# A change to a kernel

A Trainium2 kernel in Tile. Each change is traced through the code before it is run; then its result is given, and at the end why.

## The inputs

From the reference program:

~~~python
D_MODEL = 1024
BATCH = 1
SEQ = 1024
DEPTH = 1
D_MIX = D_MODEL
ATTN_WIDTH = D_MIX // 2
HEAD_DIM = 64
N_HEADS = ATTN_WIDTH // HEAD_DIM
CONV_WIDTH = D_MIX - ATTN_WIDTH
CONV_GROUPS = CONV_WIDTH // HEAD_DIM
CONV_K = 31
D_IN = 3 * ATTN_WIDTH + N_HEADS + 2 * CONV_WIDTH
D_FF = int(math.ceil((8 * D_MODEL / 3) / 256) * 256)
Q_BLOCK = 128
N_MOD = 6
EPS = 1e-6
kernel_name = "fox_conformer_hymba_adaln_trunk"
_drawn_inputs = setup_inputs
def setup_inputs(seed: int = 0) -> dict:
    key = jax.random.key(seed)
    ks = jax.random.split(key, 24)
    f32 = jnp.float32
    L, D = DEPTH, D_MODEL
    def nrm(k, shape, s):
        return jax.random.normal(k, shape, f32) * s
    x = jax.random.normal(ks[0], (BATCH, SEQ, D), f32)
    c = jax.random.normal(ks[1], (BATCH, D), f32)
    w_in = jnp.concatenate([
        nrm(ks[2], (L, D, 3 * ATTN_WIDTH), D ** -0.5),
        nrm(ks[3], (L, D, N_HEADS), 0.5 * D ** -0.5),
        nrm(ks[4], (L, D, 2 * CONV_WIDTH), D ** -0.5),
    ], axis=-1)
    b_f = 2.5 + 0.5 * jax.random.normal(ks[5], (L, N_HEADS), f32)
    conv_w = nrm(ks[6], (L, CONV_K, CONV_WIDTH), CONV_K ** -0.5)
    conv_b = nrm(ks[7], (L, CONV_WIDTH), 0.01)
    conv_ln_g = 1.0 + nrm(ks[8], (L, CONV_WIDTH), 0.05)
    conv_ln_b = nrm(ks[9], (L, CONV_WIDTH), 0.01)
    w_o = nrm(ks[10], (L, D_MIX, D), D_MIX ** -0.5)
    w_ffn_in = nrm(ks[11], (L, D, 2 * D_FF), D ** -0.5)
    w_ffn_out = nrm(ks[12], (L, D_FF, D), D_FF ** -0.5)
    mix_pre_g = 1.0 + nrm(ks[13], (L, D), 0.05)
    mix_post_g = 1.0 + nrm(ks[14], (L, D), 0.05)
    ffn_pre_g = 1.0 + nrm(ks[15], (L, D), 0.05)
    ffn_post_g = 1.0 + nrm(ks[16], (L, D), 0.05)
    ada_w = nrm(ks[17], (L, D, N_MOD * D), 0.5 * D ** -0.5)
    ada_b = nrm(ks[18], (L, N_MOD * D), 0.01)
    return {"x": x, "c": c, "w_in": w_in, "b_f": b_f, "conv_w": conv_w, "conv_b": conv_b,
            "conv_ln_g": conv_ln_g, "conv_ln_b": conv_ln_b, "w_o": w_o,
            "w_ffn_in": w_ffn_in, "w_ffn_out": w_ffn_out,
            "mix_pre_g": mix_pre_g, "mix_post_g": mix_post_g,
            "ffn_pre_g": ffn_pre_g, "ffn_post_g": ffn_post_g,
            "ada_w": ada_w, "ada_b": ada_b}
def setup_inputs(seed=0):
    import zlib
    import numpy as np
    out = dict(_drawn_inputs(seed))
    spreads = {}
    factors = {'conv_b': 8.0,
     'conv_ln_g': 3.939,
     'conv_ln_b': 34.732,
     'mix_pre_g': 3.01,
     'mix_post_g': 3.767,
     'ffn_pre_g': 2.845,
     'ffn_post_g': 4.234,
     'ada_b': 3.682}
    for name, (base, spread) in spreads.items():
        noise = np.random.default_rng([zlib.crc32(name.encode()), seed]).standard_normal(out[name].shape)
        drawn = base * np.exp(spread * noise) if base else spread * noise
        out[name] = __import__('jax').numpy.asarray(drawn.astype(out[name].dtype))
    for name, factor in factors.items():
        out[name] = (out[name] * factor).astype(out[name].dtype)
    return out
~~~

## The kernel

This version passes the check below. Parts that the changes do not touch are left out, as marked.

~~~python
from contextlib import ExitStack
import concourse.bass as bass
import concourse.tile as tile
from concourse import mybir
from concourse.masks import make_identity
from concourse._compat import with_exitstack
F32 = mybir.dt.float32
F32R = mybir.dt.float32r
BF16 = mybir.dt.bfloat16
AF = mybir.ActivationFunctionType
ALU = mybir.AluOpType
PSUM = bass.MemoryType.PSUM
DRAM = bass.MemoryType.DRAM
P = 128
S = 1024
D = 1024
NK = D // P
NT = S // P
# ... lines 19 to 21 left out
CK = 31
PAD = CK - 1
DFF = 2816
NF = DFF // P
# ... lines 26 to 39 left out
):
    nc = tc.nc
    xd = x[0]
    outd = out[0]
    w_in_v = w_in[0].rearrange("(a p) n -> p a n", p=P)
    w_o_v = w_o[0].rearrange("(a p) n -> p a n", p=P)
    w1_v = w_ffn_in[0].rearrange("(a p) n -> p a n", p=P)
    w2_v = w_ffn_out[0].rearrange("(a p) n -> p a n", p=P)
    ada_v = ada_w[0].rearrange("(a p) n -> p a n", p=P)
    def pool(name, bufs=1, side=None, space=None):
        kw = {}
        if space is not None:
            kw["space"] = space
        if side is not None:
            kw["side"] = side
        es = ExitStack()
        p = es.enter_context(tc.tile_pool(name=name, bufs=bufs, reuse_waits="tile", **kw))
        return p, es
    dram = ctx.enter_context(tc.tile_pool(name="dram", bufs=1, space=DRAM))
    mixC = dram.tile([D - AW, S], F32, name="mixC")
    mixA = dram.tile([2, AW, S], F32, name="mixA")
    ncum_d = dram.tile([NH, S], F32, name="ncum_d")
# ... lines 62 to 67 stand in the diff
    make_identity(nc, ident)
    identr = cst.tile([P, P], F32R, name="identr")
    nc.vector.tensor_copy(identr, ident)
    maskr = cst.tile([P, P], F32R, name="maskr")
    onesf = cst.tile([P, P], F32, name="onesf")
    nc.vector.memset(onesf, 1.0)
    nhalf = cst.tile([P, 8], F32, name="nhalf")
    nc.vector.memset(nhalf, -0.5)
    g1b = cst.tile([P, D], F32, name="g1b")
    HF = [slice(0, 512), slice(512, 1024)]
    NV = 76
    C_MP, C_AB, C_FP, C_CB, C_LG, C_LB = 0, 8, 56, 64, 68, 72
    bfb = cst.tile([P, NH], F32, name="bfb")
    cw = cst.tile([P, 4, CK], F32, name="cw")
    cwn = cst.tile([P, 4, CK // 2], F32, name="cwn")
    cbn = cst.tile([P, 4], F32, name="cbn")
    vT = cst.tile([P, NV], F32, name="vT")
    ab1 = cst.tile([P, 48], F32, name="ab1")
    cact = cst.tile([P, NK], F32, name="cact")
    psT, psT_es = pool("psT", 1, space=PSUM)
# ... lines 88 to 115 left out
    def rows(r0, n, src):
        d = vrows[r0 : r0 + n, :] if r0 < C_FP else vrows2[r0 - C_FP : r0 - C_FP + n, :]
        (nc.gpsimd if 0 else nc.scalar).dma_start(d, src[0].rearrange("(r q) -> r q", q=P))
# ... lines 119 to 134 left out
    def conv_turn():
# ... lines 136 to 142 left out
        nc.vector.scalar_tensor_tensor(
            cwn, cw[:, :, 0 : CK - 1 : 2], -1.0, cw[:, :, 1::2], ALU.mult, ALU.subtract)
        nc.vector.tensor_scalar(cbn, vT[:, C_CB : C_CB + 4], -2.0, 0.0, ALU.mult, ALU.add)
# ... lines 146 to 148 left out
    def rstd_of(dst, src, n):
        nc.gpsimd.tensor_scalar(dst, src, 1.0 / n, EPS, ALU.mult, ALU.add)
        nc.gpsimd.tensor_tensor(dst, dst, nhalf[:, : dst.shape[-1]], ALU.pow)
    xts = {}
    def x_load(t):
        xt = xts[t] = stp.tile([P, D], F32, tag="xt", name="xt", bufs=3)
        nc.sync.dma_start(xt, xd[t * P : (t + 1) * P, :])
        jk = stp.tile([P, D], BF16, tag="jk", name="jk", bufs=1)
        nc.scalar.activation(jk, xt, AF.Square, accum_out=ss[:, t : t + 1])
        rstd_of(rstd[:, t : t + 1], ss[:, t : t + 1], D)
    def x_scale(t):
        xt = xts.pop(t)
        if str(t) in '124':
            nc.scalar.activation(xhat[:, t, :], xt, AF.Copy, scale=rstd[:, t : t + 1])
        else:
            nc.gpsimd.tensor_scalar(xhat[:, t, :], xt, rstd[:, t : t + 1], 0.0, ALU.mult, ALU.add)
    def ada_acc(w, acc, run=None):
        run = acc if run is None else run
        nc.vector.tensor_scalar_mul(run, w[:, 0], cact[:, 0:1])
        for a in range(1, NK):
            nc.vector.scalar_tensor_tensor(
                run if a < NK - 1 else acc, w[:, a], cact[:, a : a + 1], run, ALU.mult, ALU.add)
    acol = cst.tile([P, 2, NK], F32, name="acol")
    bcol = cst.tile([P, 2, NK], F32, name="bcol")
    def ada_sc(dst, src, m, j, pre0):
        nc.vector.scalar_tensor_tensor(
            dst, src, ab1[:, m * 8 + j : m * 8 + j + 1], vT[:, pre0 + j : pre0 + j + 1], ALU.add, ALU.mult)
    def ada_sh(dst, src, m, j):
        nc.vector.tensor_tensor(dst, src, vT[:, C_AB + m * 8 + j : C_AB + m * 8 + j + 1], ALU.add)
# ... lines 178 to 183 left out
    def ada_sum(j):
        w, npe, na = aw[j], int('40100000'[j]), int('22212111'[j])
        acc = stp.tile([P, 2, 2, P], F32, tag="adac", name="adac", bufs=2)
        run = psI.tile([P, 512], F32, tag="cs", name="arun", bufs=2).rearrange("p (z m n) -> p z m n", z=2, m=2)
        aacc[j] = acc, na
        for a in range(npe, NK):
# ... lines 190 to 193 left out
            else:
                nc.vector.scalar_tensor_tensor(
                    d if a + na < NK else acc[:, z], w[:, a], cact[:, a : a + 1], d, ALU.mult, ALU.add)
    def ada_turn(j):
        acc, na = aacc.pop(j)
        w, npe = aw.pop(j), int('40100000'[j])
        pt = psI.tile([P, 512], F32, tag="cs", name="pada", bufs=2)
        for m in range(2):
            ops = [(w[:, a, m, :], cact[:, a : a + 1]) for a in range(npe)] + [
                (acc[:, z, m], onesf[:, 0:1]) for z in range(na)]
            for z, (st, mv) in enumerate(ops):
                nc.tensor.matmul(pt[:, m : m + 1], st, mv, start=z == 0, stop=z == len(ops) - 1)
        ada_sc(acol[:, 0, j : j + 1], pt[:, 1:2], 1, j, C_MP)
        ada_sh(bcol[:, 0, j : j + 1], pt[:, 0:1], 0, j)
    def ada_cols(pl, accs, engs):
# ... lines 209 to 217 left out
        for i in range(2 * NK):
            load(i + LP2)
            acc, wi = accs[i], w.pop(i)
            if engs[i] == "D":
                ada_acc(wi, acc)
            else:
# ... lines 224 to 226 left out
                else:
                    nc.gpsimd.tensor_tensor(
                        wi, wi, cact.unsqueeze(2).broadcast_to([P, NK, P]), ALU.mult)
# ... lines 230 to 233 left out
                nc.gpsimd.tensor_tensor(acc, wi[:, 0], wi[:, 1], ALU.add)
            yield
    def ada_cols_end(accs, pt):
# ... lines 237 to 240 left out
        nc.vector.tensor_tensor(ac, ac, vT[:, C_FP : C_FP + NK], ALU.mult)
        nc.vector.tensor_tensor(bc, pt[:, NK : 2 * NK], vT[:, C_AB + 3 * NK : C_AB + 4 * NK], ALU.add)
    def ada_row(pl, m, gvec, dst, n, bank):
        for h in range(D // n):
            w = pl.tile([P, NK, n], F32, tag="adaw", name="adawr", bufs=2)
            c0 = m * D + h * n
            nc.sync.dma_start(w, ada_v[:, :, c0 : c0 + n])
            br = pl.tile([P, 2, n], F32, tag="adab", name="adab", bufs=1)
            nc.sync.dma_start(br[:, 0], ada_b[0:1, c0 : c0 + n].broadcast_to([P, n]))
            nc.sync.dma_start(br[:, 1], gvec[0:1, h * n : (h + 1) * n].broadcast_to([P, n]))
            yield
            acc = pl.tile([P, n], F32, tag="adac", name="adacr", bufs=2)
            ada_acc(w, acc, bank("adar")[:, :n])
            yield
            pt = bank("padar")
            nc.tensor.matmul(pt[:, :n], onesf, acc, start=True, stop=True)
            d = dst[:, h * n : (h + 1) * n]
            nc.vector.tensor_tensor(d, pt[:, :n], br[:, 0], ALU.add)
            nc.vector.tensor_tensor(d, d, br[:, 1], ALU.mult)
    WT = 4 * 264
    def split(raw, hi, lo, eng):
        nc.scalar.copy(hi, raw)
        eng.tensor_tensor(lo, raw, hi.bitcast(F32), ALU.subtract)
    def wload(src, a, n, eng, pl=None):
        if pl is None:
            raw = wst.tile([P, WT], F32, tag="raw", name="raw", bufs=2)
            hi = wst.tile([P, WT], F32R, tag="whi", name="whi", bufs=2)
            lo = wst.tile([P, WT], F32R, tag="wlo", name="wlo", bufs=2)
        else:
            raw, hi, lo = [
                pl.tile([P, a * n], dt, name=nm) for nm, dt in (("raw1", F32), ("whi1", F32R), ("wlo1", F32R))]
        nc.sync.dma_start(raw[:, : a * n].rearrange("p (a n) -> p a n", n=n), src)
        split(raw[:, : a * n], hi[:, : a * n], lo[:, : a * n], eng)
# ... lines 274 to 279 left out
    def rcopy(dst, src):
        nc.sync.dma_start(dst.bitcast(F32) if dst.dtype == F32R else dst,
                          src.bitcast(F32) if src.dtype == F32R else src)
    def wcol(col0):
        return wload(w_in_v[:, :, col0 : col0 + P], NK, P, WENG)
    def projmm(w, h):
        wh, wl = w
        pt = gbank("mm")
        for a in range(NK):
            mm3(pt, wh[:, a], wl[:, a], hTh[:, a, HF[h]], hTl[:, a, HF[h]], a == 0, a == NK - 1)
        return pt
    def pump(n):
        for _ in range(min(n, len(pool_work))):
            pool_work.pop(0)()
# ... lines 294 to 297 left out
    def proj(col0, use, nxt=None):
        ahead(col0, lambda: wcol(col0))
        w = ready.pop(col0)
# ... lines 301 to 315 left out
    POOL_UNITS = [(int(z[0]), int(z[1])) for z in "00,01,11".split(",")]
    pool_work = []
    def conv_sig(sgs, pgate):
        sg = cvp.tile([P, 512], F32, tag="sg", name="sg", bufs=2)
        nc.scalar.activation(sg, pgate, AF.Sigmoid)
        sgs.append(sg)
    def conv_glu(u, h, pval, sg):
        nc.vector.tensor_tensor(u[:, PAD + h * 512 : PAD + (h + 1) * 512], pval, sg, ALU.mult)
# ... lines 324 to 330 left out
    def conv_unit(cb, h, u, eng, put):
        acc = cvp.tile([P, 512], F32, tag=f"ca{cb}{h}", name="cacc", bufs=1)
        cacc[cb, h] = acc
        ps = psI.tile([P, 512], F32, tag="cs", name="csum", bufs=2) if eng is nc.vector else None
        def tap(j):
            def f():
                w = cw[:, cb, j : j + 1]
                us = u[:, h * 512 + j : h * 512 + j + 512]
                if j == 0:
                    eng.tensor_scalar(
                        acc if ps is None else ps, us, w, vT[:, C_CB + cb : C_CB + cb + 1], ALU.mult, ALU.add)
                elif eng is nc.vector:
                    eng.scalar_tensor_tensor(ps if j < CK - 1 else acc, us, w, ps, ALU.mult, ALU.add)
                else:
                    tmp = cvp.tile([P, 512], F32, tag="ctmp", name="ctmp", bufs=2)
                    if 1:
                        nc.scalar.activation(tmp, us, AF.Copy, scale=w)
                    else:
                        eng.tensor_scalar(tmp, us, w, 0.0, ALU.mult, ALU.add)
                    eng.tensor_tensor(acc, acc, tmp, ALU.add)
# ... lines 351 to 353 left out
    def conv_pair(cb, u):
        acc = cvp.tile([P, S], F32, tag=f"cq{cb}", name="cacc", bufs=1)
        for h in range(2):
            cacc[cb, h] = acc[:, HF[h]]
        N, M = S // 2, CK // 2
        pa, pb = [psI.tile([P, 512], F32, tag="cs", name="csum", bufs=2) for _ in range(2)]
        sm = cvp.tile([P, N + M - 1], F32, tag="csm", name="csm", bufs=1)
        bias = vT[:, C_CB + cb : C_CB + cb + 1]
        w = lambda j: cw[:, cb, j : j + 1]
        at = lambda j, n=N: u[:, j : j + 2 * n - 1 : 2]
        v = nc.vector
        later(v.tensor_scalar, pa, at(0), w(0), bias, ALU.mult, ALU.add)
        for j in range(2, CK, 2):
            later(v.scalar_tensor_tensor, pa, at(j), w(j), pa, ALU.mult, ALU.add)
        later(v.tensor_scalar, pb, at(1), w(1), 0.0, ALU.mult, ALU.add)
        for j in range(3, CK, 2):
            later(v.scalar_tensor_tensor, pb if j < CK - 2 else acc[:, 0::2], at(j), w(j), pb, ALU.mult, ALU.add)
        later(v.tensor_tensor, sm, at(1, N + M - 1), at(2, N + M - 1), ALU.add)
        pb = pb[:, : N - 1]
        later(v.scalar_tensor_tensor, pb, pa[:, 1:], cbn[:, cb : cb + 1], acc[:, 0 : S - 2 : 2], ALU.add, ALU.add)
        later(v.tensor_tensor, acc[:, 0::2], pa, acc[:, 0::2], ALU.add)
        for i in range(M):
            later(v.scalar_tensor_tensor, pb, sm[:, i : i + N - 1], cwn[:, cb, i : i + 1], pb, ALU.mult, ALU.add)
        later(v.scalar_tensor_tensor, acc[:, 1 : S - 1 : 2], sm[:, M : M + N - 1], w(CK - 1), pb, ALU.mult, ALU.subtract)
        jk = cvp.tile([P, CK], F32, tag="cjk", name="cjk", bufs=1)
        later(lambda: v.tensor_tensor_reduce(
            out=jk, in0=u[:, S - 1 : S - 1 + CK], in1=cw[:, cb, :], scale=1.0, scalar=bias,
            op0=ALU.mult, op1=ALU.add, accum_out=acc[:, S - 1 : S]))
    def conv_taps(cb, u):
        if cb >= 2:
            return conv_pair(cb, u)
        for h in range(2):
            if (cb, h) in POOL_UNITS:
                conv_unit(cb, h, u, nc.gpsimd, pool_work.append)
# ... lines 388 to 390 left out
        with tc.high_priority(offset=-2000):
# ... lines 392 to 395 left out
    def g_load(i):
        col0 = (CG0, CV0)[i]
        graw[i] = wst.tile([P, WT], F32, tag="raw", name="raw", bufs=2)
        nc.sync.dma_start(graw[i][:, :D].rearrange("p (a n) -> p a n", n=P), w_in_v[:, :, col0 : col0 + P])
    def g_split(i):
        raw = graw.pop(i)
        hi = wst.tile([P, WT], F32R, tag="whi", name="whi", bufs=2)
        lo = wst.tile([P, WT], F32R, tag="wlo", name="wlo", bufs=2)
        split(raw[:, :D], hi[:, :D], lo[:, :D], nc.gpsimd if str(i) in '8' else nc.vector)
# ... lines 405 to 407 left out
        pt = tps[a, h] = tbank("ptx")
# ... lines 409 to 412 left out
    def h_scale(a, h):
        h32 = h32s[a, h] = stp.tile([P, 512], F32, tag="h32", name="h32", bufs=3)
        nc.scalar.activation(
            h32, tps.pop((a, h)), AF.Identity, bias=bcol[:, 0, a : a + 1], scale=acol[:, 0, a : a + 1])
    def h_split(a, h):
        split(h32s.pop((a, h)), hTh[:, a, HF[h]], hTl[:, a, HF[h]], nc.gpsimd)
    def h_mm(a, h):
        for i in range(NG):
            wh, wl = g0[i]
            mm3(pg[i][h], wh[:, a], wl[:, a], hTh[:, a, HF[h]], hTl[:, a, HF[h]], a == 0, a == NK - 1)
# ... lines 423 to 425 left out
    with tc.manual_schedule(engines={k for k, v in {
            mybir.EngineType.PE: "P", mybir.EngineType.DVE: "V", mybir.EngineType.Activation: "A", mybir.EngineType.Pool: "G", mybir.EngineType.SP: "S"}.items() if v in "PVAGS"}):
# ... lines 428 to 440 left out
    ms_es = ExitStack()
    if 1:
        ms_es.enter_context(tc.manual_schedule(engines={mybir.EngineType.Pool, mybir.EngineType.Activation}))
    col = lambda c0: (c0, lambda: wcol(c0))
    def vw(g, z):
        n = 256 + (0 if g else NH)
        def f():
            if z == 0:
                raw = wst.tile([P, WT], F32, tag="raw", name="raw", bufs=2)
                hi = wst.tile([P, WT], F32R, tag="whi", name="whi", bufs=2)
                lo = wst.tile([P, WT], F32R, tag="wlo", name="wlo", bufs=2)
            else:
                raw, hi, lo = [vxp.tile([P, 4 * n], dt, name=f"{nm}{g}")
                               for nm, dt in (("vraw", F32), ("vhi", F32R), ("vlo", F32R))]
            v = lambda t: t[:, : 4 * n].rearrange("p (a n) -> p a n", n=n)
            nc.sync.dma_start(v(raw)[:, :, :256], w_in_v[:, 4 * z : 4 * z + 4, V0 + g * 256 : V0 + (g + 1) * 256])
            if g == 0:
                nc.sync.dma_start(v(raw)[:, :, 256:], w_in_v[:, 4 * z : 4 * z + 4, F0 : F0 + NH])
            split(raw[:, : 4 * n], hi[:, : 4 * n], lo[:, : 4 * n], WENG)
            return v(hi), v(lo)
# ... lines 461 to 471 left out
    for _ in ada_row(adp, 2, mix_post_g, g1b, 512, tbank):
# ... lines 473 to 508 left out
    for g in range(2):
# ... lines 510 to 515 left out
        for t in range(NT):
# ... lines 517 to 523 left out
            for a in range(NK):
                wh, wl = ws[a // 4]
                ts_ = slice(t * P, (t + 1) * P)
# ... lines 527 to 538 left out
    A, B = slice(0, HD), slice(HD, P)
# ... lines 540 to 551 left out
    def kq(pr, after=lambda: None):
# ... lines 553 to 583 left out
    def kq_back(hd):
        pr, e = divmod(hd, 2)
        k2, q2, q3 = heads[hd] = [kq_tile(g, hd) for g in ("k2", "q2", "q3")]
        d = qk_d[pr]
        cs = slice(0, S)
# ... lines 589 to 592 left out
    def conv_norm(t):
        pt = (tbank if 0 else gbank)("ptl")
# ... lines 595 to 597 left out
        bs = lnp.tile([P, 6], F32, tag="bs", name="bs")
# ... lines 599 to 616 left out
    eng = {mybir.EngineType.PE: "P", mybir.EngineType.DVE: "V", mybir.EngineType.Activation: "A", mybir.EngineType.Pool: "G"}
# ... lines 618 to 625 left out
        for _ in range(n):
# ... lines 627 to 635 left out
    for pr in range(1, 2):
# ... lines 637 to 644 left out
        for _ in range(LS):
# ... lines 646 to 659 left out
    def nck0_tile():
        nck0.append(wst.tile([P, WT], F32, tag="raw", name="raw", bufs=2)[:, :S])
        return nck0[0]
    ms_es.close()
    ms_es.enter_context(tc.manual_schedule(engines={k for k, v in eng.items() if v in "AG"}))
    for pr in range(2, 4):
# ... lines 666 to 668 left out
    for _ in ada2:
# ... lines 670 to 697 left out
    class Unit:
# ... lines 699 to 702 left out
        def chunks(self):
# ... lines 704 to 706 left out
            for i in (2 * j, 2 * j + 1):
                W = (i + 1) * P
                qs = slice(i * P, (i + 1) * P)
# ... lines 710 to 713 left out
                for z in range(nch):
                    c0 = z * 512
# ... lines 716 to 732 left out
                    def exp(pm=pm, nm=nm, W=W, nch=nch):
                        nc.scalar.activation(
                            pm[:, :W], pm[:, :W], AF.Exp, bias=nm[:, nch - 1 : nch], scale=-1.0,
                            accum_out=nm[:, 2:3])
# ... lines 737 to 748 left out
        def out(self):
            hd, j, pv = self.hd, self.j, self.pv
            ao = atp.tile([P, 256], F32, tag="ao", name="ao", bufs=2)
# ... lines 752 to 758 left out
    class Group:
# ... lines 760 to 762 left out
        def transposes(self):
# ... lines 764 to 776 left out
            self.cols = slice(P if self.diag else 0, 512)
        def high(self):
            nc.scalar.copy(self.hl[0][:, self.cols], self.pt[:, self.cols])
        def low(self):
            cs = self.cols
            nc.vector.tensor_tensor(
                self.hl[1][:, cs], self.pt[:, cs], self.hl[0][:, cs].bitcast(F32), ALU.subtract)
        def products(self):
            u = self.u
            nb = 2 * u.j + 2
            for bb in range(2):
                b = self.b0 + bb
                st = vv[:, b, u.hd].rearrange("p two d -> p (two d)")
                c0 = 256 * (1 - bb if self.diag else bb)
                for z in range(2):
                    nc.tensor.matmul(
                        u.pv[:, :256], st, self.hl[z][:, c0 : c0 + 256],
# ... lines 794 to 799 left out
    def w_o_work():
        tags = "raw,whi,wlo".split(",")
        raws = []
        def load(i):
            if i < NK:
                n, c = divmod(i, NK // 2)
                raws.append(wst.tile([P, WT], F32, tag=tags[i % len(tags)], name="raw", bufs=2)[:, :D].rearrange("p (a n) -> p a n", n=512))
                (nc.sync, nc.scalar, nc.gpsimd)[2].dma_start(raws[i], w_o_v[:, 2 * c : 2 * c + 2, HF[n]])
        for i in range(1):
            load(i)
        for i in range(NK):
            n, c = divmod(i, NK // 2)
            load(i + 1)
            for z in range(2):
                yield
                split(raws[i][:, z], woh[:, 2 * c + z, HF[n]], wol[:, 2 * c + z, HF[n]], nc.vector)
    def head_load(hd):
# ... lines 817 to 820 left out
        if hd == 1:
            heads[1].append(kq_tile("q3", 1))
            q_place(heads[1][2], 1, qk_d[0, 3], slice(0, S))
# ... lines 824 to 838 left out
    ms_es = ExitStack()
    ms_es.enter_context(tc.manual_schedule(engines={k for k, v in eng.items() if v in "P"}))
# ... lines 841 to 843 left out
    pend = []
    defer = []
    PO, LP = 0, 2
    def pv_step():
        if len(pend) >= LP or (pend and g is None):
            p = pend.pop(0)
            p.products()
            if p.end:
                defer.append(p.u.out())
# ... lines 853 to 858 left out
    while True:
# ... lines 860 to 869 left out
        while nsc < want:
# ... lines 871 to 876 left out
            run.append(c)
# ... lines 878 to 886 left out
        for c in run:
            if c[2] is not None:
                c[2]()
                defer.append(c[3])
# ... lines 891 to 895 left out
        if s > 0 and g is None and not pend:
            break
        if g is not None:
            pend.append(g)
# ... lines 900 to 902 left out
    ms_es.close()
# ... lines 904 to 910 left out
    g2b = g2p.tile([P, D], F32, name="g2b")
# ... lines 912 to 920 left out
    (b11, b12), (b21, b22) = bf
    def b_split(i, src):
        for a in range(4):
            split(src[:, a], bop[i][0][:, a], bop[i][1][:, a], nc.vector)
    def h2_t(xt, t):
        hh, cs = t // 4, slice(t % 4 * P, (t % 4 + 1) * P)
        for z in range(2):
# ... lines 928 to 931 left out
            for c in range(4):
                a = 4 * z + c
                dst, src = bf[z][hh][:, c, cs], pt[:, c * P : (c + 1) * P]
                sc, sh = acol[:, 1, a : a + 1], bcol[:, 1, a : a + 1]
                if t >= 7 and c % 2:
                    nc.vector.tensor_scalar(dst, src, sc, sh, ALU.mult, ALU.add)
                else:
                    nc.scalar.activation(dst, src, AF.Identity, bias=sh, scale=sc)
    def h2_sums(t):
        cs = slice(t % 4 * P, (t % 4 + 1) * P)
        e = nc.vector if str(t) in "67" else nc.gpsimd
        e.tensor_tensor(b1[:, :, cs], b11[:, :, cs], b22[:, :, cs], ALU.add)
        e.tensor_tensor(b21[:, :, cs], b21[:, :, cs], b22[:, :, cs], ALU.add)
        e = nc.vector if str(t) in "6" else nc.gpsimd
        e.tensor_tensor(b11[:, :, cs], b11[:, :, cs], b12[:, :, cs], ALU.add)
        e.tensor_tensor(b12[:, :, cs], b12[:, :, cs], b22[:, :, cs], ALU.subtract)
    yp, yp_es = pool("yp", 2)
    def fw_load(f):
        raws = []
        for c0 in (f * P, DFF + f * P):
            raw = wst.tile([P, WT], F32, tag="raw", name="raw", bufs=2)
            nc.sync.dma_start(raw[:, :D].rearrange("p (a n) -> p a n", n=P), w1_v[:, :, c0 : c0 + P])
            raws.append(raw)
# ... lines 955 to 962 left out
    def fw_operands(blk, ids):
        hi, lo = fw_tile("h", ids), fw_tile("l", ids)
        sm = None
        if any(len(AOPS[i]) == 3 for i in ids):
            sm = fwp["s"].tile([P, 1024], F32, tag="sm", name="sm", bufs=fwp["n"])
        srcs = []
        for z, i in enumerate(ids):
            o = AOPS[i]
            if len(o) == 3:
                d = sm[:, z * 512 : (z + 1) * 512]
                nc.gpsimd.tensor_tensor(d, blk[o[0]], blk[o[2]], o[1])
                srcs.append(d)
            else:
                srcs.append(blk[o[0]])
        if len(ids) == 2 and all(len(AOPS[i]) == 3 for i in ids):
            split(sm, hi, lo, nc.vector)
        else:
            for z in range(len(ids)):
                zs = slice(z * 512, (z + 1) * 512)
                split(srcs[z], hi[:, zs], lo[:, zs], nc.vector)
        return {i: (hi[:, z * 512 : (z + 1) * 512], lo[:, z * 512 : (z + 1) * 512]) for z, i in enumerate(ids)}
# ... lines 984 to 991 left out
    def early(f):
        u = fw0.tile([P, 1024], F32, tag="sm", name="u_e", bufs=1)
        hi, lo = [fw0.tile([P, 1024], F32R, name=f"e{z}{f}") for z in "hl"]
        nc.sync.dma_start(
            u.rearrange("p (a n) -> p a n", n=P), w1_v[:, :, DFF + f * P : DFF + (f + 1) * P])
        for z in (1, 0):
            zs = slice(z * 512, (z + 1) * 512)
            if z == 0:
                nc.gpsimd.tensor_tensor(u[:, zs], u[:, zs], u[:, 512:], ALU.add)
            split(u[:, zs], hi[:, zs], lo[:, zs], nc.vector)
        return {i: (hi[:, zs], lo[:, zs]) for i, zs in ((2, slice(0, 512)), (4, slice(512, 1024)))}
    def product(i, w):
        pt = psB.tile([P, 512], F32, tag="mm", name="mm", bufs=6)
        for a in range(4):
            cs = slice(a * P, (a + 1) * P)
            mm3(pt, w[0][:, cs], w[1][:, cs], bop[i][0][:, a], bop[i][1][:, a], a == 0, a == 3)
# ... lines 1008 to 1011 left out
    ss2 = cst.tile([P, NT, 4], F32, name="ss2")
    ss3 = cst.tile([P, 2], F32, name="ss3")
    def h2_tile(t, xt):
        h2_t(xt, t)
        if t == 3:
            with tc.high_priority(offset=-100):
                b_split(2, b11)
                for a in range(4):
                    nc.gpsimd.tensor_tensor(b1[:, a], b21[:, a], b11[:, a], ALU.subtract)
                b_split(4, b1)
        elif t > 3:
            h2_sums(t)
    def mix_load(t):
        ts_ = slice(t * P, (t + 1) * P)
        raw = wst.tile([P, WT], F32, tag="raw", name="raw", bufs=2)
        hi = wst.tile([P, WT], F32R, tag="whi", name="whi", bufs=2)
        lo = wst.tile([P, WT], F32R, tag="wlo", name="wlo", bufs=2)
        v = lambda t: t[:, :D].rearrange("p (a n) -> p a n", n=P)
        ml = wst.tile([P, WT], F32, tag="raw", name="raw", bufs=2)[:, :512].rearrange("p (a n) -> p a n", n=P)
        nc.sync.dma_start(ml, mixA_v[1, :, :, ts_])
        nc.sync.dma_start(v(raw)[:, :4], mixA_v[0, :, :, ts_])
        nc.sync.dma_start(v(raw)[:, 4:], mixC_v[:, :, ts_])
        (nc.vector if t in [int(z) for z in "0"] else nc.gpsimd).tensor_tensor(v(raw)[:, :4], v(raw)[:, :4], ml, ALU.add)
        split(raw[:, :D], hi[:, :D], lo[:, :D], WENG)
# ... lines 1036 to 1039 left out
    for t in range(NT):
# ... lines 1041 to 1043 left out
        mh, ml = mx.pop(t) if t in mx else mix_load(t)
# ... lines 1045 to 1050 left out
        for n in range(2):
            py = pys[n]
            for a in range(NK):
                if t == 0 and n == 1:
                    next(wo, None)
                mm3(py, mh[:, a], ml[:, a], woh[:, a, HF[n]], wol[:, a, HF[n]], a == 0, a == NK - 1)
            nc.scalar.activation(yt[:, HF[n]], py, AF.Square, accum_out=ss2[:, t, n : n + 1])
        nc.vector.tensor_tensor(ss2[:, t, 2:3], ss2[:, t, 0:1], ss2[:, t, 1:2], ALU.add)
        rstd_of(ss2[:, t, 3:4], ss2[:, t, 2:3], D)
        for n in range(2):
            nc.vector.scalar_tensor_tensor(
                yt[:, HF[n]], pys[n], ss2[:, t, 3:4], g1b[:, HF[n]], ALU.mult, ALU.mult)
        nc.vector.tensor_tensor(yt, yt, xt, ALU.add)
        nc.sync.dma_start(x1_d[t * P : (t + 1) * P, :], yt)
        nc.scalar.activation(xt, yt, AF.Square, accum_out=ss[:, t : t + 1])
        rstd_of(rstd[:, t : t + 1], ss[:, t : t + 1], D)
        (nc.vector if t == 7 else nc.gpsimd).tensor_scalar(xt, yt, rstd[:, t : t + 1], 0.0, ALU.mult, ALU.add)
        done.append((t, xt))
        if len(done) > 1:
            h2_tile(*done.pop(0))
# ... lines 1071 to 1075 left out
    for f in range(NE):
        ps = []
        for i in (2, 4):
            ps.append(product(i, ew[f][i]))
            if (f, i) == ((0, 2), (0, 4), (1, 2), (1, 4))[2]:
                h2_tile(*done.pop(0))
        first.append(ps)
    blk = fw_load(0)
    ws = {}
    with tc.high_priority(offset=-60):
        for ids in GROUPS[1:3]:
            ws.update(fw_operands(blk, ids))
    for i, src in ((5, b22), (1, b1), (7, b21)):
        b_split(i, src)
# ... lines 1090 to 1096 left out
    add, sub = ALU.add, ALU.subtract
    tt = nc.vector.tensor_tensor
    def sums24(f, m, m4):
        m2, u0, p = [fwe.tile([P, 512], F32, tag=g, name=g, bufs=2) for g in ("m2", "u0", "p")]
        nc.scalar.copy(m2, m)
        tt(u0, m4, m2, add)
        if f < NE:
            nc.scalar.copy(p, m4)
            m4 = p
        return m2, u0, p, m4
    firsts = [sums24(f, *first[f]) for f in range(NE)]
    for i, src in ((3, b12), (6, b11)):
        b_split(i, src)
    bfp_es.close()
    fw, fw_es = pool("fw", 1)
    def ft(name, bufs=1):
        return fw.tile([P, 512], F32, tag=name, name=name, bufs=bufs)
    row2 = ada_row(fw, 5, ffn_post_g, g2b, 128, tbank)
    fwp.update(l=fw, s=fw, n=2)
    for _ in range(2):
        fw.tile([P, 1024], F32, tag="sm", name="sm", bufs=2)
# ... lines 1118 to 1134 stand in the diff
            m = product(2, cur[2])
            m2, u0, p, m4 = sums24(f, m, product(4, cur[4]))
        m5, y = ft("m5"), ft("y")
        g0, g1, u1 = ft("g0"), ft("g1"), ft("u1", 2)
        if f + 1 < NF:
            ws = fw_all(f + 1)
        if f + 1 == NF:
            pre = [out_operands(k) for k in range(2)]
        m = product(5, cur[5])
        nc.scalar.copy(m5, m)
        tt(p, m4, m5, sub)
        m = product(1, cur[1])
        tt(g0, m, p, add)
        tt(y, m, m2, sub)
        m = product(7, cur[7])
        tt(g0, m, g0, add)
        m = product(3, cur[3])
        tt(g1, m, m5, add)
        tt(y, m, y, add)
        m = product(6, cur[6])
        tt(u1, m, y, add)
        for h, (g, u) in enumerate(((g0, u0), (g1, u1))):
# ... lines 1157 to 1162 stand in the diff
        pass
    fw_es.close()
    fwe_es.close()
    h2r_es.close()
    fwr_es.close()
    h2q_es.close()
# ... lines 1169 to 1251 stand in the diff
        return x1
# ... lines 1253 to 1260 stand in the diff
    def finish(t, ys, x1):
        for n in range(2):
# ... lines 1263 to 1399 stand in the diff
        qs, ms_ = slice(q * 256, (q + 1) * 256), slice(512 + q * 256, 768 + q * 256)
# ... lines 1401 to 1419 stand in the diff
    g2p_es.close()
    psC_es.close()
_INS = ["x", "c", "w_in", "b_f", "conv_w", "conv_b", "conv_ln_g", "conv_ln_b", "w_o",
        "w_ffn_in", "w_ffn_out", "mix_pre_g", "mix_post_g", "ffn_pre_g", "ffn_post_g",
        "ada_w", "ada_b"]
_OUTS = [((1, 1024, 1024), "float32")]
def kernel(**inputs):
    import numpy as _np
    import concourse.bacc as _bacc
    import concourse.tile as _tile
    from concourse import mybir as _mybir
    from concourse.bass_utils import run_bass_kernel_spmd as _run
    nc = _bacc.Bacc("TRN2", target_bir_lowering=False, num_devices=1, dynamic_dma_scratch_size=1024)
    arrays, args = {}, []
    for name in _INS:
        a = _np.ascontiguousarray(inputs[name])
        arrays[f"in_{name}_dram"] = a
        args.append(nc.dram_tensor(f"in_{name}_dram", a.shape, _mybir.dt.from_np(a.dtype), kind="ExternalInput").ap())
    for i, (shape, dtype) in enumerate(_OUTS):
        dt = _mybir.dt.from_np(_np.dtype(dtype))
        args.append(nc.dram_tensor(f"out_{i}_dram", shape, dt, kind="ExternalOutput").ap())
# ... lines 1441 to 1443 left out
    got = tuple(r.results[0][f"out_{i}_dram"] for i in range(len(_OUTS)))
    return got[0]
~~~

## The check

Each version is built for the chip and then run in the instruction-level simulator with its race detector on. The run must end, and the outputs must be finite and agree with the reference within bounds. A version can fail by a data race, a semaphore race, a deadlock, NaN or inf, wrong values, a read of memory that it has not written, or a refusal by the build. The simulator fills memory that was never written with NaN and refuses most reads of bytes that still belong to an earlier tile. Tile gives a tile its slot at its first write; tiles of one tag take their slots in the order in which the code first writes them, while other ready work may be reordered; a deadlock over slots is found when the kernel is built. The race detector takes semaphore waits and drains, with what follows from them, as order. Queue order serves between TensorE's matmuls and transposes, except in the row-tile case below; on another engine it does not order a compute instruction's write after an earlier compute instruction's read, whatever the distance. It also counts as data races, when nothing orders them, two engines on one PSUM bank and 32-partition quadrant, reads included; two matmuls from different row tiles of one tiling mode into one bank and quadrant; and two Pool instructions in which different Q7 cores both read or both write the same 16 partitions, the cores being counted from each operand's start partition. A wait on an engine's compute instruction covers its earlier compute instructions. Most reads of SBUF or PSUM bytes last written under another tensor's name are refused, padding included.

## Change 1, to the kernel above

~~~diff
--- before.py
+++ after.py
@@ -62,6 +62,7 @@
     x1_d = dram.tile([S, D], F32, name="x1_d")
     qk_d = dram.tile([4, 4, P, S], F32, name="qk_d")
     act_d = dram.tile([NF, P, S], F32, name="act_d")
+    sum_d = dram.tile([4, NF // 2, P, 512], F32, name="sum_d")
     cst = ctx.enter_context(tc.tile_pool(name="cst", bufs=1))
     wst = ctx.enter_context(tc.tile_pool(name="wst", bufs=2))
     ident = cst.tile([P, P], F32, name="ident")
@@ -1118,17 +1119,35 @@
     for g in ("g0", "g1", "y"):
         ft(g)
     def out_operands(k):
-        d, w = [wst.tile([P, WT], F32, tag="raw", name="raw", bufs=2) for _ in range(2)]
+        d = wst.tile([P, WT], F32, tag="raw", name="raw", bufs=2)
         hi = wst.tile([P, WT], F32R, tag="whi", name="whi", bufs=2)
         lo = wst.tile([P, WT], F32R, tag="wlo", name="wlo", bufs=2)
         nc.sync.dma_start(d[:, :512], act_d[k, :, HF[0]])
-        for z in range(2):
-            nc.sync.dma_start(w[:, z * 512 : (z + 1) * 512], w2_v[:, z * (NF // 2) + k, HF[1]])
-        nc.gpsimd.tensor_tensor(d[:, 512:1024], w[:, :512], w[:, 512:1024], sub)
+        nc.sync.dma_start(d[:, 512:1024], w2_v[:, k, HF[0]])
         split(d[:, :1024], hi[:, :1024], lo[:, :1024], nc.vector)
         return hi, lo
+    def act_sums(f, u0, u1, old, s4):
+        k = f % NH2
+        pt = nc.gpsimd.tensor_tensor
+        if f < NH2:
+            pt(s4, u0, u1, sub)
+            nc.sync.dma_start(sum_d[0, k], s4)
+            return
+        s1, s2 = old
+        pt(s2, u1, s2, sub)
+        nc.sync.dma_start(sum_d[2, k], s2)
+        pt(s4, u0, s2, sub)
+        nc.sync.dma_start(sum_d[3, k], s4)
+        pt(s1, u1, s1, add)
+        nc.sync.dma_start(sum_d[1, k], s1)
+    NH2 = NF // 2
     for f in range(NF):
         cur = ws
+        old = None
+        if f >= NH2:
+            old = ft("s1", 1), ft("s2", 1)
+            nc.sync.dma_start(old[0], act_d[f - NH2, :, HF[1]])
+            nc.sync.dma_start(old[1], sum_d[0, f - NH2])
         if f < NE:
             m2, u0, p, m4 = firsts[f]
         else:
@@ -1157,6 +1176,7 @@
             nc.scalar.activation(g, g, AF.Silu)
             (nc.vector if f == NF - 1 else nc.gpsimd).tensor_tensor(u, u, g, ALU.mult)
             ([nc.gpsimd, nc.scalar, nc.sync][0] if f >= NF - 1 else nc.sync).dma_start(act_d[f, :, HF[h]], u)
+        act_sums(f, u0, u1, old, g1)
         if f >= 4:
             next(row2, None)
     for _ in row2:
@@ -1169,83 +1189,57 @@
     h2p_es.close()
     psB_es.close()
     psT_es.close()
-    NH2 = NF // 2
     psC, psC_es = pool("psC", 1, space=PSUM)
     op, op_es = pool("op", 1)
     ob, ob_es = pool("ob", 1, side="right")
-    blocks = {}
-    otiles = {}
-    for b in ("a22", "b22"):
-        for k in reversed(range(NH2)):
-            otiles[b, k] = ob.tile([P, 512], F32, name=f"{b}{k}")
-    def a_load(b, k):
-        r, z = int(b[0]) - 1, int(b[1]) - 1
-        if b == "22":
-            t = otiles["a22", k]
-        else:
-            t = op.tile([P, 512], F32, tag=f"a11{k}" if b == "11" else f"ax{k}", name="ablk", bufs=1)
-        nc.sync.dma_start(t, act_d[z * NH2 + k, :, HF[r]])
-        blocks["a" + b, k] = t
-    def w2_load(b, k):
-        z, n = int(b[0]) - 1, int(b[1]) - 1
-        if b == "22":
-            t = otiles["b22", k]
-        elif b == "11":
-            t = op.tile([P, 512], F32, tag=f"b11{k}", name="bblk", bufs=1)
-        else:
-            t = op.tile([P, 512], F32, tag="bs", name="bblk", bufs=4)
-        nc.sync.dma_start(t, w2_v[:, z * NH2 + k, HF[n]])
-        blocks["b" + b, k] = t
-    PRODS = (
-        (3, ("11",), ("12", sub, "22"), ("a11", "b12", "b22")),
-        (1, ("11", add, "22"), ("11", add, "22"), ("a22", "b11")),
-        (4, ("22",), ("21", sub, "11"), ("b21",)),
-        (7, ("12", sub, "22"), ("21", add, "22"), ("a12", "b21")),
-        (5, ("11", add, "12"), ("22",), ("b12",)),
-        (2, ("21", add, "22"), ("11",), ("a21",)),
-        (6, ("21", sub, "11"), ("sum",), ()),
-    )
-    seq = [(pr, k) for pr in PRODS for k in range(NH2)]
-    def loads(i):
-        if i < len(seq):
-            pr, k = seq[i]
-            for b in pr[3]:
-                (a_load if b[0] == "a" else w2_load)(b[1:], k)
-    def operand_sums(pr, k):
-        _, ao, bo, _ = pr
-        sm = None
-        if len(ao) == 3 or len(bo) == 3:
-            if pr[0] == 6 and k >= NH2 - 4:
-                sm = op.tile([P, 512], F32, tag="bs", name="sm6", bufs=4)
-            else:
-                sm = wst.tile([P, WT], F32, tag="raw", name="raw", bufs=2)
-        srcs = []
-        for z, (o, c) in enumerate(((ao, "a"), (bo, "b"))):
-            zs = slice(z * 512, (z + 1) * 512)
-            if len(o) == 3:
-                eng = nc.vector if c == "b" and len(ao) == 3 else nc.gpsimd
-                eng.tensor_tensor(sm[:, zs], blocks[c + o[0], k], blocks[c + o[2], k], o[1])
-                srcs.append(sm[:, zs])
-            else:
-                srcs.append(blocks[c + o[0], k])
-        return sm, srcs
-    def operand_split(pr, sums, hi, lo):
-        sm, srcs = sums
-        if len(pr[1]) == 3 and len(pr[2]) == 3:
-            split(sm[:, :1024], hi[:, :1024], lo[:, :1024], nc.vector)
-        else:
-            for z in range(2):
-                zs = slice(z * 512, (z + 1) * 512)
-                split(srcs[z], hi[:, zs], lo[:, zs], nc.vector)
-    def w2_sum(k):
-        t = op.tile([P, 512], F32, name=f"bsum{k}", bufs=1)
-        tt(t, blocks["b11", k], blocks["b12", k], add)
-        blocks["bsum", k] = t
+    tb, vb = [[ob.tile([P, 512], F32, name=f"{g}{k}", bufs=1) for k in range(NH2)] for g in "tv"]
+    ub = [op.tile([P, 512], F32, name=f"u{k}", bufs=1) for k in range(NH2)]
+    L_, R_ = slice(0, 512), slice(512, 1024)
+    def a_src(r, z, k):
+        return act_d[(z - 1) * NH2 + k, :, HF[r - 1]]
+    def b_src(z, n, k):
+        return w2_v[:, (z - 1) * NH2 + k, HF[n - 1]]
+    A_SRC = {1: lambda k: a_src(1, 1, k), 2: lambda k: a_src(1, 2, k), 3: lambda k: sum_d[3, k],
+             4: lambda k: a_src(2, 2, k), 5: lambda k: sum_d[1, k], 6: lambda k: sum_d[2, k], 7: lambda k: sum_d[0, k]}
+    B_SRC = {2: (2, 1), 3: (2, 2), 4: (2, 1)}
+    B_KEPT = {1: ub, 5: tb, 6: ub, 7: vb}
+    ORDER = (1, 6, 2, 5, 7, 3, 4)
+    NLD = 8
+    seq = [(i, k) for i in ORDER for k in range(NH2)]
+    n = len(seq)
+    src = {}
+    def ld_tile():
+        return op.tile([P, 1024], F32, tag="ld", name="ld", bufs=NLD)
+    def loads(j):
+        if j >= n:
+            return
+        i, k = seq[j]
+        if i == 1:
+            nc.sync.dma_start(ub[k], b_src(1, 1, k))
+        elif i == 6:
+            nc.sync.dma_start(tb[k], b_src(1, 2, k))
+            nc.sync.dma_start(vb[k], b_src(2, 2, k))
+        if j < len(pre):
+            return
+        d = src[j] = ld_tile()
+        nc.sync.dma_start(d[:, L_], A_SRC[i](k))
+        if i in B_SRC:
+            nc.sync.dma_start(d[:, R_], b_src(*B_SRC[i], k))
+    def prep_sums(j):
+        if j >= n:
+            return
+        i, k = seq[j]
+        pt = nc.gpsimd.tensor_tensor
+        if i == 6:
+            pt(vb[k], vb[k], tb[k], sub)
+            pt(tb[k], tb[k], ub[k], sub)
+            pt(ub[k], ub[k], vb[k], add)
+        elif i == 4:
+            d = src[j]
+            pt(d[:, R_], ub[k], d[:, R_], sub)
     def opmm(ps, t, hi, lo, first, last):
         ts_ = slice(t * P, (t + 1) * P)
         mm3(ps, hi[:, ts_], lo[:, ts_], hi[:, 512:1024], lo[:, 512:1024], first, last)
-    def ctile(n, t):
-        return op.tile([P, 512], F32, tag=f"c{n}{t}", name="c", bufs=1)
     def x1_load(t, pl, tag, bufs):
         x1 = pl.tile([P, D], F32, tag=tag, name="x1", bufs=bufs)
         nc.sync.dma_start(x1, x1_d[t * P : (t + 1) * P, :])
@@ -1253,8 +1247,6 @@
     def sumsq(t, n, src):
         jk = op.tile([P, 512], BF16, tag="jk4", name="jk4", bufs=2)
         nc.scalar.activation(jk, src, AF.Square, accum_out=ss2[:, t, n : n + 1])
-    def scaled(c, n, eng):
-        eng.tensor_tensor(c, c, g2b[:, HF[n]], ALU.mult)
     def rms(t):
         nc.vector.tensor_tensor(ss2[:, t, 2:3], ss2[:, t, 0:1], ss2[:, t, 1:2], ALU.add)
         rstd_of(ss2[:, t, 3:4], ss2[:, t, 2:3], D)
@@ -1263,137 +1255,122 @@
             nc.vector.scalar_tensor_tensor(
                 ys[n], ys[n], ss2[:, t, 3:4], x1[:, HF[n]], ALU.mult, ALU.add)
             nc.sync.dma_start(outd[t * P : (t + 1) * P, HF[n]], ys[n])
+    C = {(c, t): op.tile([P, 512], F32, name=f"c{c}{t}", bufs=1) for c in ("11", "12", "22", "u3") for t in range(4)}
     pend = []
     def evac(i, t, m):
-        def q(f, *a, at=0):
-            pend.append((at, lambda: f(*a)))
-        def new(c, copy=True):
-            C[c, t] = ctile(c, t)
-            if copy:
-                nc.scalar.copy(C[c, t], m)
-        def acc(c, op=add):
-            if op == add:
-                tt(C[c, t], m, C[c, t], add)
-            else:
-                tt(C[c, t], C[c, t], m, sub)
-        if i == 3:
-            q(new, 12)
-        elif i == 1:
-            q(new, 11)
-            new(22, False)
-            q(tt, C[22, t], m, C[12, t], add)
-        elif i == 4:
-            q(new, 21)
-            q(acc, 11)
-        elif i == 7:
-            q(acc, 11)
-        elif i == 5:
-            def c1():
-                acc(11, sub)
-                sumsq(t, 0, C[11, t])
-            def c2():
-                acc(12)
-                sumsq(t, 1, C[12, t])
-            def c3():
-                rms(t)
-                for n in range(2):
-                    scaled(C[11 + n, t], n, nc.gpsimd if n <= 0 else nc.vector)
-            x1 = x1_load(t, op, "x1", 2) if t < 2 else None
-            def c4():
-                finish(t, (C[11, t], C[12, t]), x1 or x1_load(t, op, "x1", 2))
-            q(c1, at=2 * t)
-            q(c2, at=2 * t + 1)
-            q(c3, at=2 * t + 3)
-            q(c4, at=2 * t + 6)
+        def q(f, at=0):
+            pend.append((at, f))
+        c11, c12, c22, u3 = [C[c, t] for c in ("11", "12", "22", "u3")]
+        if i == 1:
+            q(lambda: nc.scalar.copy(c11, m))
+        elif i == 6:
+            q(lambda: tt(c12, m, c11, add))
         elif i == 2:
             def c1():
-                acc(21)
-                sumsq(4 + t, 0, C[21, t])
-            q(acc, 22, sub)
+                tt(c11, m, c11, add)
+                sumsq(t, 0, c11)
+                nc.gpsimd.tensor_tensor(c11, c11, g2b[:, HF[0]], ALU.mult)
             q(c1)
-            q(lambda: scaled(C[21, t], 0, nc.gpsimd))
-    PF = 4
-    C = {}
+        elif i == 5:
+            q(lambda: nc.scalar.copy(c22, m))
+        elif i == 7:
+            def c1():
+                tt(u3, m, c12, add)
+                nc.gpsimd.tensor_tensor(c12, c12, c22, add)
+                nc.gpsimd.tensor_tensor(c22, u3, c22, add)
+            def c2():
+                sumsq(4 + t, 1, c22)
+                nc.gpsimd.tensor_tensor(c22, c22, g2b[:, HF[1]], ALU.mult)
+            q(c1)
+            q(c2, 1)
+        elif i == 3:
+            x1 = x1_load(t, op, "x1", 2) if t < 2 else None
+            def c1():
+                tt(c12, m, c12, add)
+                sumsq(t, 1, c12)
+            def c2():
+                rms(t)
+                nc.gpsimd.tensor_tensor(c12, c12, g2b[:, HF[1]], ALU.mult)
+            def c3():
+                finish(t, (c11, c12), x1 or x1_load(t, op, "x1", 2))
+            q(c1, 2 * t)
+            q(c2, 2 * t + 2)
+            q(c3, 2 * t + 5)
+    PF, S1, S2 = 6, 3, 1
     KL = 6
-    n = len(seq)
-    sums, ops, late = {}, {}, []
-    def prep_sums(j):
-        if j < n:
-            sums[j] = operand_sums(*seq[j])
+    ops, late = {}, []
     def prep_split(j):
         nonlocal ol, ol_es, x1s
         if j >= n:
             return
-        pr, k = seq[j]
-        if pr[0] == 6 and k == 0:
+        i, k = seq[j]
+        if i == 4 and k == 0:
             ob_es.close()
             ol, ol_es = pool("ol", 1, side="right")
-            x1s = [x1_load(4 + t, *((op, "x1", 2) if t < 2 else (ol, f"x1{t}", 1))) for t in range(4)]
-        if pr[0] == 6 and k >= NH2 - KL + 2:
+            x1s = [x1_load(4 + t, ol, f"x1{t}", 1) for t in range(4)]
+        if i == 4 and k >= NH2 - KL + 2:
             hi, lo = [ol.tile([P, 1024], F32R, tag=f"{g}{k}", name=g, bufs=1) for g in ("hi", "lo")]
         else:
             hi = wst.tile([P, WT], F32R, tag="whi", name="whi", bufs=2)
             lo = wst.tile([P, WT], F32R, tag="wlo", name="wlo", bufs=2)
-        if pr[0] == 6 and k >= NH2 - KL:
+        if i == 4 and k >= NH2 - KL:
             late.append((k, hi, lo))
-        operand_split(pr, sums.pop(j), hi, lo)
+        d = src.pop(j)
+        if i in B_KEPT:
+            split(d[:, L_], hi[:, L_], lo[:, L_], nc.vector)
+            split(B_KEPT[i][k], hi[:, R_], lo[:, R_], nc.vector)
+        else:
+            split(d, hi[:, :1024], lo[:, :1024], nc.vector)
         ops[j] = hi, lo
-        if pr[0] == 5:
-            w2_sum(k)
     ol = ol_es = x1s = None
     ms_es = ExitStack()
-    if 1:
-        ms_es.enter_context(tc.manual_schedule(engines={mybir.EngineType.SP}))
+    ms_es.enter_context(tc.manual_schedule(engines={mybir.EngineType.SP}))
     for j in range(PF):
         loads(j)
-    S1, S2 = 2, 1
     ops.update(enumerate(pre))
-    for j in range(len(pre), S1):
-        prep_sums(j)
     for j in range(len(pre), S2):
         prep_split(j)
-    for j, (pr, k) in enumerate(seq):
-        i = pr[0]
+    for j, (i, k) in enumerate(seq):
         if k == 0:
             m = [psC.tile([P, 512], F32, tag="o", name=f"m{t}", bufs=8) for t in range(4)]
         loads(j + PF)
-        if j + S1 >= len(pre):
-            prep_sums(j + S1)
+        prep_sums(j + S1)
         if j + S2 >= len(pre):
             prep_split(j + S2)
         if k >= 1:
             for _ in range(-(-len(pend) // max(1, NH2 - 2 - k))):
                 pend.pop(0)[1]()
         hi, lo = ops.pop(j)
-        if i != 6 or k < NH2 - KL:
+        if i != 4 or k < NH2 - KL:
             for t in range(4):
                 opmm(m[t], t, hi, lo, k == 0, k == NH2 - 1)
-        if k == NH2 - 1 and i != 6:
+        if k == NH2 - 1 and i != 4:
             for t in range(4):
                 evac(i, t, m[t])
             pend.sort(key=lambda z: z[0])
+    assert not pend
     ms_es.enter_context(tc.manual_schedule(engines={mybir.EngineType.DVE, mybir.EngineType.Pool}))
-    y2 = []
+    y1 = []
     def finish_part(t, n):
-        ys = (C[21, t], y2[t])[n]
+        ys = (y1[t], C["22", t])[n]
         nc.vector.scalar_tensor_tensor(
             ys, ys, ss2[:, 4 + t, 3:4], x1s[t][:, HF[n]], ALU.mult, ALU.add)
         nc.sync.dma_start(outd[(4 + t) * P : (5 + t) * P, HF[n]], ys)
     for t in range(3):
         for k, hi, lo in late:
             opmm(m[t], t, hi, lo, k == 0, k == NH2 - 1)
-        tt(C[22, t], m[t], C[22, t], add)
-        sumsq(4 + t, 1, C[22, t])
-        y2.append(op.tile([P, 512], F32, tag="bs", name="y2", bufs=4))
-        e = nc.gpsimd if str(t) in "012" else nc.vector
-        e.tensor_tensor(y2[t], C[22, t], g2b[:, HF[1]], ALU.mult)
+        u3 = C["u3", t]
+        tt(u3, u3, m[t], sub)
+        sumsq(4 + t, 0, u3)
+        y1.append(ld_tile()[:, :512])
+        nc.gpsimd.tensor_tensor(y1[t], u3, g2b[:, HF[0]], ALU.mult)
+        if t:
+            finish_part(t - 1, 1)
+        rms(4 + t)
         if t:
             finish_part(t - 1, 0)
-        rms(4 + t)
-        if t:
-            finish_part(t - 1, 1)
-    y2.append(op.tile([P, 512], F32, tag="bs", name="y2", bufs=4))
-    c22, ts_, rs = C[22, 3], slice(3 * P, 4 * P), ss2[:, 7]
+    y1.append(ld_tile()[:, :512])
+    u3, ts_, rs = C["u3", 3], slice(3 * P, 4 * P), ss2[:, 7]
     jk = op.tile([P, 512], BF16, tag="jk4", name="jk4", bufs=2)
     banks = m[3], psC.tile([P, 512], F32, tag="o", name="mq", bufs=8)
     for q in range(2):
@@ -1401,19 +1378,19 @@
         for z, (k, hi, lo) in enumerate(late):
             mm3(banks[q][:, qs], hi[:, ts_], lo[:, ts_], hi[:, ms_], lo[:, ms_], q == 1 and z == 0, z == KL - 1)
         if q == 0:
-            tt(c22, m[3], c22, add)
+            tt(u3, u3, m[3], sub)
         else:
-            tt(c22[:, qs], banks[1][:, qs], c22[:, qs], add)
-        nc.scalar.activation(jk[:, qs], c22[:, qs], AF.Square, accum_out=ss3[:, q : q + 1])
-        tt(y2[3][:, qs], c22[:, qs], g2b[:, ms_], ALU.mult)
+            tt(u3[:, qs], u3[:, qs], banks[1][:, qs], sub)
+        nc.scalar.activation(jk[:, qs], u3[:, qs], AF.Square, accum_out=ss3[:, q : q + 1])
+        tt(y1[3][:, qs], u3[:, qs], g2b[:, qs], ALU.mult)
         if q == 0:
-            finish_part(2, 0)
-        tt(rs[:, q + 1 : q + 2], rs[:, q : q + 1], ss3[:, q : q + 1], add)
+            finish_part(2, 1)
+        tt(rs[:, 2:3] if q else rs[:, 0:1], rs[:, 0:1] if q else rs[:, 1:2], ss3[:, q : q + 1], add)
     rstd_of(rs[:, 3:4], rs[:, 2:3], D)
-    finish_part(2, 1)
-    for c0, w, src in ((0, 512, C[21, 3]), (512, 256, y2[3][:, :256]), (768, 256, y2[3][:, 256:])):
-        nc.vector.scalar_tensor_tensor(src, src, rs[:, 3:4], x1s[3][:, c0 : c0 + w], ALU.mult, ALU.add)
-        nc.sync.dma_start(outd[7 * P :, c0 : c0 + w], src)
+    finish_part(2, 0)
+    for c0, w, y in ((512, 512, C["22", 3]), (0, 256, y1[3][:, :256]), (256, 256, y1[3][:, 256:])):
+        nc.vector.scalar_tensor_tensor(y, y, rs[:, 3:4], x1s[3][:, c0 : c0 + w], ALU.mult, ALU.add)
+        nc.sync.dma_start(outd[7 * P :, c0 : c0 + w], y)
     ms_es.close()
     ol_es.close()
     op_es.close()
~~~

### Trace

1. Hunks in order.
 - DRAM gains `sum_d` [4, 11, P, 512].
 - `out_operands` now takes one `raw` tile instead of two and loads a plain w2 block.
 - `act_sums` is new: Pool operations on `u0`, `u1`, `g1` and `fw` tiles `s1`, `s2` (tags new), with SP DMAs to and from `sum_d` and `act_d`.
 - `NH2` moves up.
 - The product stage changes: `tb`, `vb` in `ob`; `ub`, tag `ld` (8 bufs of 4 KiB) and the `C` tiles in `op`; new order 1,6,2,5,7,3,4; new `evac`; PF=6, S1=3, S2=1; `ol` holds four x1 tiles.
 - The tail now finishes the lower left block from `u3`, with `y1` in `ld` slots.

2. Activation sums. For f<11, u0=a11 and u1=a21. `pt(s4, u0, u1, sub)` stores a11-a21 in sum_d[0]. For f=11, `old` holds act_d[0, HF[1]]=a21 and sum_d[0,0]=a11-a21. Then s2=a22-a11+a21 (sum_d[2]), s4=a12-s2 (sum_d[3]), s1=a22+a21 (sum_d[1]). The last trip, f=21, uses index 10. These are S3, S2, S4 and S1 of the Winograd form. `s2` is consumed in place before s4 reads it, as intended.

3. Does `g1` as s4 destroy live data? `tensor_tensor(u, u, g)` for h=1 precedes `act_sums`, and the next write of `g1` is in the next trip on a one-buffer tag, so it waits for the release after the DMA of s4. `u0` and `u1` are read by both the act_d DMA and the sums and written by neither. All are SBUF tiles (`fw`, `fwe`), legal for Pool. Every operation starts at partition 0 over 128 partitions, so each Q7 core keeps its own 16.

4. DRAM order: `old[1]` reads sum_d[0, f-11], written eleven trips earlier; the later product loads read sum_d[0..3]. The Trainium skill's DMA page says that two DMAs on one queue are not ordered, so a semaphore is required. `sum_d` comes from the `dram` tile pool, whose accesses are tracked like those of `act_d`, so each read carries a wait. No untracked access is found.

5. B side. `i == 1` loads ub=b11, `i == 6` loads tb=b12, vb=b22. The sums give vb=b22-b12=T3, tb=b12-b11=T1, ub=b11+T3=T2. Product 4 gives T2-b21. A_SRC: 1 a11, 2 a12, 3 S4, 4 a22, 5 S1, 6 S2, 7 S3. All seven pairs match.

6. Is ub[k] overwritten before product 1 has split it? seq index 11+k is summed at trip 8+k; index k was split at trip k-1, or k<2 came from `pre`. Those first two still load ub[0], ub[1], because the load stands ahead of `if j < len(pre): return`. Loads of index 11 are issued at trip 5, sums at trip 8, split at trip 10. Middle: index 33 (product 5) is split at trip 32 from tb. Last: index 76 is loaded at trip 70, summed at 73, split at 75. Every read follows its writer. Pool in-place chains such as tb read then tb written are tracked tile accesses, with waits.

7. Half-written `ld` tiles: for kept products only L_ is loaded, and `split(d[:, L_], ...)` reads only that. For 2, 3 and 4 both halves are loaded before `split(d, ...)`. Slots: before the split of j+1, tiles j+1 to j+6 are live, six of eight. `whi`/`wlo`: at trip 1, `prep_split(2)` needs pre[0]'s slot, whose matmuls were emitted at trip 0. No cycle.

8. Evacuation algebra. c11=P1; c12=P6+P1=U2; c11+=P2; c22=P5; u3=P7+U2; c12=U2+P5; c22=U3+P5; c12+=P3; u3-=P4. This is Winograd's result, c21 being u3. In c1 of 7, DVE reads c12 before Pool overwrites it; the tile dependency orders it.

9. Pend counts. Product 3 queues 12 with keys c1 0,2,4,6; c2 2,4,6,8; c3 5,7,9,11, so each t runs c1, c2, c3. During product 4 trips k=1..8 pop 2,2,2,2,1,1,1,1=12, so `assert not pend` holds. Eight items pop one per trip through k=8. Each product's banks are thus emptied before the eight-buffer tag comes round. x1 tiles 2 and 3 wait for `finish` 0 and 1, which stand earlier on SP and DVE. `rms` follows both `sumsq` calls.

10. `ob_es.close()` runs at trip 65, in the prep of index 66. tb's last reader is product 5 and vb's product 7 (split at most at trip 53), both emitted. Product 4's sums read `ub`, in `op`. `ol` takes 16+32=48 KiB against `ob`'s 44, but `op` falls from about 138 to 22+32+32+8+2=96 KiB, so it fits.

11. FFN space: s1 and s2 add 4 KiB to `fw`. The total there includes hidden `fw_tile` tags and bop pools, so it cannot be formed. The printed parts are large, so this stays an open risk.

12. Tail. late is k=5..10; k=5,6 sit in the two `whi` slots, the rest in `ol`. For t<3, `tt(u3, u3, m[t], sub)` has one PSUM input. sumsq column 0 is new, column 1 came from c2 of product 7. For t=3, q=0: rs[0]=rs[1]+ss3[0]; q=1: rs[2]=rs[0]+ss3[1]. Columns 256:512 of u3 first lose the partial sum k<5 from m[3], then banks[1], begun with start at q=1. Correct. y1 uses g2b[:, qs], columns 0:512; c22 was scaled by HF[1]. Output offsets 512, 0 and 256 match. Four y1 tiles fit eight `ld` slots.

13. Names: `n = len(seq)` is not rebound in the outer scope, `pre` and `NH2` exist before use, and `src` is a dict only after the earlier loops. `split` takes its own arguments.

14. Weighing: the algebra, slot counts, SP order and last-reader checks all close. The riskiest new access is the in-place rewrite of `ub`, closed by `prep_sums(j + S1)` coming after product 1's splits. What remains is the 4 KiB of `fw`, which would be a build refusal. The forecast is a pass.

Verdict before the run: it passes the check (chance of passing: 80 in 100).

### Result

The version passed the check. It also gave the right result on a Trainium2 chip.

## Why change 1 passed

A near version deadlocked:

~~~text
DeadlockException: Deadlock detected!
Tile x1_10777 (needed by I-10778, InstDMACopy from kernel.py::1259) is waiting for a slot of tag 'x1' (without tag= or offset=, a tile's tag is its name) of pool 'op' (bufs=2); all of that tag's slots are held by x1_10753, x1_10755.
If the tiles on a line above must be live at the same time, raise bufs= for their tag or give some of them another tag.
  line 1436, in kernel: with _tile.TileContext(nc) as tc:
~~~

From that version to this one (the hunks that bear on the fault; 12 others are left out):

~~~diff
--- before.py
+++ after.py
@@ -1320,5 +1308,5 @@
             ob_es.close()
             ol, ol_es = pool("ol", 1, side="right")
-            x1s = [x1_load(4 + t, *((op, "x1", 2) if t < 2 else (ol, f"x1{t}", 1))) for t in range(4)]
+            x1s = [x1_load(4 + t, ol, f"x1{t}", 1) for t in range(4)]
         if i == 4 and k >= NH2 - KL + 2:
             hi, lo = [ol.tile([P, 1024], F32R, tag=f"{g}{k}", name=g, bufs=1) for g in ("hi", "lo")]
~~~

The place that could most easily have broken is the order of first writes on tag `x1` of pool `op`, which has two slots. Product 4 starts at index 66, so `prep_split(66)` runs in trip 65. That trip ends with product 3's `evac`, which calls `x1_load(t, op, "x1", 2)` for t = 0 and 1. The tiles for rows 4+t are therefore written first, yet `finish_part` and the last loop read them only in the tail.

The near version had `*((op, "x1", 2) if t < 2 else ...)`. Its tiles for rows 4 and 5 took both `x1` slots. The next request, very likely product 3's t = 0, needed a slot that only tail instructions free, and those need product 4's last loads, which stand behind that request on SP, whose order `manual_schedule` fixes. The message gives the tag, `bufs=2` and two holders, `x1_10753` and `x1_10755`, two ids apart as successive loads would be. It does not name the rows.

Here `x1_load(4 + t, ol, f"x1{t}", 1)` gives each of the four its own tag in `ol`. Tag `x1` then serves only rows 0 to 3, and tiles 2 and 3 are loaded inside their own finish, after finishes 0 and 1. The old kernel kept the shared tag safely, because product 5's finishes were written during product 2, before product 6's early loads in product 2's last trip. Two rules decide it: first writes in code order per tag, which is stated with the check, and SP's written order, which `manual_schedule` fixes, so that the waiting load holds up the loads behind it; the message itself shows only the waiting tile and the two that hold the slots.

The trace in hindsight. Steps 9 and 10 came closest: step 9 shows that tiles 2 and 3 wait for finishes that "stand earlier", and step 10 counts the four `x1` tiles in `ol`. Neither notes that those four are requested in trip 65 before product 3's `evac`, which is why two of them may not take both slots of tag `x1`. The recounts agree: pops 2,2,2,2,1,1,1,1 = 12; `ol` 16+32 = 48 KiB; `ob` 44; `op` 138 to 96; six of eight `ld` tiles live. Step 11 rested on left-out tiles, and the build settles that 4 KiB more fits. Step 4 assumed that DRAM tile accesses are tracked, and the clean race check bears that out for the simulator.

To carry over. When a reordering puts an early load for a later phase beside the current phase's loads, list the first writes of the shared tag in code order, and check that no long-lived tile takes a slot that an earlier-finishing consumer still needs.
